# A change to a kernel

A Trainium2 kernel in raw Bass. Each change is traced through the code before it is run; then its result is given, and at the end why.

## The inputs

From the reference program:

~~~python
D_MODEL = 1024
BATCH = 1
SEQ = 256
DEPTH = 2
PLE_DIM = 256
ROPE_THETA = 500000.0
NORM_EPS = 1e-6
Q_BLOCK = 128
DA_HEADS = 4
DA_DQK = 64
DA_DV = 2 * DA_DQK
DA_ROT = DA_DQK // 4
SSD_HEADS = 8
SSD_HEADDIM = 64
SSD_DINNER = SSD_HEADS * SSD_HEADDIM
SSD_GROUPS = 2
SSD_DSTATE = 128
SSD_CONV = 4
SSD_CHUNK = 128
SSD_CONV_DIM = SSD_DINNER + 2 * SSD_GROUPS * SSD_DSTATE
GLA_HEADS = 4
GLA_DK = 64
GLA_DV = 128
GLA_GATE_RANK = 16
GLA_GATE_NORMALIZER = 16.0
GLA_CHUNK = 64
DA_WIDTH = DA_HEADS * DA_DV
GLA_WIDTH = GLA_HEADS * GLA_DV
MIX_WIDTH = DA_WIDTH + SSD_DINNER + GLA_WIDTH
D_FF = -(-8 * D_MODEL // (3 * 256)) * 256
IN_SIZES = (
    DA_HEADS * 2 * DA_DQK,
    DA_HEADS * 2 * DA_DQK,
    DA_WIDTH,
    SSD_DINNER,
    SSD_CONV_DIM,
    SSD_HEADS,
    GLA_HEADS * GLA_DK,
    GLA_HEADS * GLA_DK,
    GLA_WIDTH,
    GLA_WIDTH,
    GLA_GATE_RANK,
)
IN_COLS = sum(IN_SIZES)
IN_SPLITS = tuple(int(v) for v in np.cumsum(IN_SIZES)[:-1])
DEPTH_2 = 1
def setup_inputs(seed=0):
    out = dict(first_inputs(seed))
    for name, value in second_inputs(seed + 1).items():
        if name != "x":
            out[name + "_2"] = value
    return out
def setup_inputs(seed=0):
    import zlib
    import numpy as np
    out = dict(_drawn_inputs(seed))
    spreads = {}
    factors = {'da_q_norm': 3.383,
     'da_k_norm': 4.221,
     'da_lambda_q1': 2.843,
     'da_sub_norm': 3.709,
     'ssd_norm': 2.718,
     'gla_b_gate': 5.251,
     'gla_norm': 3.696,
     'norm1_g_2': 3.499,
     'hg_lower_bounds_2': 3.283,
     'hg_norm_g_2': 5.91,
     'conv_b_2': 3.985,
     'lru_b_r_2': 8.0,
     'lru_b_i_2': 7.051,
     'norm2_g_2': 3.295,
     'b_group_2': 4.441,
     'b_router_2': 5.323,
     'final_g_2': 2.818}
    for name, (base, spread) in spreads.items():
        noise = np.random.default_rng([zlib.crc32(name.encode()), seed]).standard_normal(out[name].shape)
        drawn = base * np.exp(spread * noise) if base else spread * noise
        out[name] = __import__('jax').numpy.asarray(drawn.astype(out[name].dtype))
    for name, factor in factors.items():
        out[name] = (out[name] * factor).astype(out[name].dtype)
    return out
~~~

## The kernel

This version passes the check below. Parts that the changes do not touch are left out, as marked.

~~~python
import math
from contextlib import ExitStack
import concourse.bass as bass
from concourse import mybir
import numpy as np
F32 = mybir.dt.float32
I32 = mybir.dt.int32
ACT = mybir.ActivationFunctionType
ALU = mybir.AluOpType
AX = mybir.AxisListType
P = 128
D = 1024
KD = D // P
SEQ = 256
# ... lines 15 to 17 left out
SLOT = 4096
NB = 3
NPS = 8
DA_H, DQK, DV, ROT = 4, 64, 128, 16
ROPE_THETA = 500000.0
SSD_H, SSD_P, SSD_N, SSD_G, CONV = 8, 64, 128, 2, 4
# ... lines 24 to 27 left out
KM = MIX // P
COL = dict(q=0, k=512, v=1024, z=1536, xbc=2048, dt=3072, gq=3080, gk=3336, gv=3592, gg=4104, lr=4616)
NM = 16
NTOK = NM + SEQ
# ... lines 32 to 39 left out
NXS = 8
# ... lines 41 to 50 left out
UNITS = 12
def unit_tiles(first, last):
    return [(("unit", u), 1) for u in range(first, last + 1)]
SECOND_TILES = (
    [("m1", 4), ("hf", 4), ("hq", 2)]
    + [tile for i in range(4) for tile in ((("lx", i), 2), (("lev", i), 2))]
# ... lines 57 to 63 stand in the diff
    first, n = {}, 0
    for name, count in [("cp", 2)]:
        first[name] = n
# ... lines 67 to 75 left out
        first[name] = n
        n += count
    return first, n
TILE, N_TILES = number_tiles()
TURN_TILE, ROUTE_TILE, RANK_TILE = (TILE["m2"], TILE["m2b"]), (TILE["rt"], TILE["rtb"]), (TILE["rk"], TILE["rkb"])
ROWS1 = 58
CP1 = dict(an=0, fn=8, cw=16, cb=48, gb=56)
CP2 = dict(n1=0, lb=8, cw=16, cb=48, br=56, bi=64, lam=72)
BC1 = dict(gq=(0, 64), gk=(64, 64), lq1=(128, 64), lk1=(192, 64), lq2=(256, 64), lk2=(320, 64),
           gsub=(384, 128), dtb=(512, 8), alog=(520, 8), dsk=(528, 8), ssdn=(536, 512), glan=(1048, 128))
NBC1 = 1176
BC2 = dict(hgn=(0, 512), fin=(512, 1024), bg=(1536, 4), brt=(1540, 32))
NBC2 = 1572
# ... lines 89 to 94 stand in the diff
def first_loads(d, layer):
    w = d["w_in"][layer].rearrange("(k p) n -> p k n", p=P)
    T = lambda name: TILE[name, layer]
    out = []
    def cols(c0, n, tile):
        out.append(([(0, KD, n, w[:, :, c0:c0 + n])], ("full", tile)))
    cols(COL["q"], 512, T("q") + 1)
# ... lines 102 to 125 left out
        out.append(([(0, n, D, v[:, k:k + n, :])], ("full", last_tile) if last_tile is not None and k + n == k_chunks else ("used",)))
def second_loads(d):
    w = d["w_in_2"][0].rearrange("(k p) n -> p k n", p=P)
    out = []
    def cols(c0, tile):
        out.append(([(0, KD, 512, w[:, :, c0:c0 + 512])], ("full", tile)))
    cols(512, TILE["hf"] + 3)
    cols(0, TILE["hq"] + 1)
    cols(2048, TILE["lx", 1] + 1)
    cols(2560, TILE["lx", 3] + 1)
    cols(1024, TILE["hi", 2])
    cols(1536, TILE["hog", 1])
    for i in range(2):
# ... lines 139 to 150 stand in the diff
    LOADS = first_loads(d, 0) + first_loads(d, 1) + second_loads(d)
    n, freed = 0, []
    for _, by in LOADS:
        if by[0] == "used":
            n += 1
            freed.append(("used", n))
        else:
            freed.append(by)
    N_LOADS = len(LOADS)
    assert len(first_loads(d, 0)) == LAYER_CHUNKS
    full_at, filled = [], [0] * NB
# ... lines 162 to 164 left out
    with ExitStack() as ctx:
        def sb(name, shape, dt=F32):
            return ctx.enter_context(nc.sbuf_tensor(name, shape, dt))
        sems = {}
        def sem(name):
            if name not in sems:
                sems[name] = ctx.enter_context(nc.semaphore(name))
            return sems[name]
        ring = sb("weights", [P, NB, SLOT])
        h = sb("h", [P, NT, D])
        hmeta = sb("h_meta", [P, D])
        xT = sb("xT", [P, KM, NTOK])
        xn = sb("xn", [P, NT, D])
# ... lines 178 to 211 left out
        psum = [ctx.enter_context(nc.psum_tensor(f"bank{i}", [P, 512], F32)) for i in range(NPS)]
# ... lines 213 to 250 left out
        mflat = mix[:, :, :].rearrange("p a b -> p (a b)")
# ... lines 252 to 272 left out
        lx = c.take(KD, NTOK + CONV - 1)
        ly = c.take(KD, SEQ)
        ga = c.take(KD, SEQ)
        gb = c.take(KD, SEQ)
        og = c.take(NT, 512)
# ... lines 278 to 285 left out
        S = c.take(2, HG_H, P)
# ... lines 287 to 290 left out
        xc = c.take(KD, NTOK)
        ra = c.take(KD, NTOK)
        iu = c.take(KD, NTOK)
        th = c.take(KD, NTOK)
        def heads(v):
            return v.rearrange("p (a b) -> p a b", a=HG_H)
        spare = arena[:, 22400 - SLOT:22400]
        wlev = [heads(mflat[:, 0:1024]), heads(spare[:, 0:1024])]
        qlev = [heads(mflat[:, 1024:2048]), heads(spare[:, 1024:2048])]
        klev = [heads(mflat[:, 2048:3072]), heads(spare[:, 2048:3072])]
        ket = heads(spare[:, 3072:3584])
        kem = heads(spare[:, 3584:4096])
        gel = spare[:, 0:2048].rearrange("p (a b) -> p a b", a=KD)
# ... lines 304 to 309 stand in the diff
        yE = c.take(D)
        pickw = c.take(NT, 2 * SL)
        pickT = c.take(NT * P)
        rank = c.take(NT, NE)
        pick = c.take(NT, P)
        assert c.at <= 22400 - SLOT
        hidE = mflat[:, 128:640]
# ... lines 317 to 325 left out
        first, second = s8[:, 8:10, :], s8[:, 10:12, :]
# ... lines 327 to 339 left out
        def slot(ch, k, n, off=0):
            return ring[:, ch % NB, off:off + k * n].rearrange("p (k n) -> p k n", k=k)
# ... lines 342 to 344 left out
            def next(self, name, by=1):
                self.seen[name] = self.seen.get(name, 0) + by
                return self.seen[name]
        def psum_full(tile):
            return sem(f"psum_full{tile % NPS}")
        def psum_free(tile):
            return sem(f"psum_free{tile % NPS}")
        def fills(tile):
            return tile // NPS + 1
        def chunk_full(ch):
            return sem(f"chunk_full{ch % NB}")
        def gate_up_blocks(ch):
            v = ring[:, ch % NB, :].rearrange("p (q k n) -> p q k n", q=2, k=KD)
            return lambda i, l: v[:, :, 4 * l:4 * l + 4, P * i:P * i + P]
# ... lines 359 to 364 stand in the diff
        def x_blocks(first):
            v = xT[:, first:first + 4, NM:NTOK].rearrange("p (a l) n -> p a l n", l=2)
            return lambda i, l: v[:, :, l, P * i:P * i + P]
# ... lines 368 to 385 left out
        def _(sp):
            sp.dma_start(h[:, :, :], d["x"][0].rearrange("(t p) n -> p t n", p=P)).then_inc(sem("x_loaded"), 16)
            for ch, (parts, _) in enumerate(LOADS):
                if ch >= NB:
                    kind, at = freed[ch - NB]
                    if kind == "used":
                        sp.wait_ge(sem("chunks_used"), at)
                    else:
                        sp.wait_ge(psum_full(at), fills(at))
                for off, k, nn, src, *part in parts:
                    dst = slot(ch, k, nn, off)
                    if part:
                        dst = dst[:, :, part[0][0]:part[0][1]]
                    sp.dma_start(dst, src).then_inc(sem(f"chunk_full{ch % NB}"), 16)
# ... lines 400 to 403 left out
            def expert_load(at, c6, pair):
# ... lines 405 to 408 left out
                sp.dma_start(expert_slot[at], v).then_inc(sem(f"expert_chunk{at}"), 16)
            def chunk_used(n, c6):
                if c6 < 2:
                    sp.wait_ge(sem("gate_full"), n + 1)
                elif c6 < 4:
                    sp.wait_ge(sem("up_full"), n + 1)
                else:
                    sp.wait_ge(sem("y_full"), n * 2 + 2)
            def ring_free(q):
                kind, at = freed[N_LOADS - NB + q]
                if kind == "used":
# ... lines 420 to 426 stand in the diff
            sp.wait_ge(sem("merged_ready"), 4)
            for i in range(2, 6):
                expert_load(i, i, 0)
# ... lines 430 to 437 left out
            for k in range(KE):
                for e in range(2):
                    i = 6 * PAIRS - 2 + e
                    sp.dma_start(expert_slot[i % NXS][:, D * k:D * k + D], wsrc[4 + e][NE - 2 + e][:, D * k:D * k + D]).then_inc(sem(f"last_down{k}"), 16)
            sp.wait_ge(sem("passes_ready"), 1)
# ... lines 443 to 451 left out
            for t in range(NT):
                sp.wait_ge(sem("xn_ready"), NT * (2 * DEPTH + 1) + t + 1)
                sp.dma_start(out[0, P * t:P * t + P, :], xn[:, t, :]).then_inc(sem("out_stored"), 16)
            sp.wait_ge(sem("out_stored"), 16 * NT)
# ... lines 456 to 531 left out
        def _(pe):
            n = Counts()
            mm = nc.tensor.matmul
            def claim(tile):
                if tile >= NPS:
                    pe.wait_ge(psum_free(tile - NPS), fills(tile - NPS))
                return psum[tile % NPS]
# ... lines 539 to 596 left out
                        ins.then_inc(sem("chunks_used"), 1)
                return ch + (k_chunks + 3) // 4
            def seven(tile, name, a, a_sum, w, w_sum, first, last):
                lhs, rhs = dict(p1=(a(0, 0), w(0, 0)), p2=(a(0, 1), w(1, 0)), p3=(a_sum(3), w(1, 1)), p4=(a(1, 1), w_sum(3)),
                                p5=(a_sum(0), w_sum(0)), p6=(a_sum(1), w_sum(1)), p7=(a_sum(2), w_sum(2)))[name]
# ... lines 602 to 613 left out
            for layer in range(DEPTH):
# ... lines 615 to 670 left out
                for i in range(3):
                    tile = T("xbT") + i
                    b = claim(tile)
                    for j in range(4 if i < 2 else 2):
                        src = cx[:, j, P * i:P * i + P] if i < 2 else cx[:, 4 + j, 0:P]
# ... lines 676 to 799 left out
                out(0, "p6", "p5", "p3").then_inc(sem("chunks_used"), 1)
# ... lines 801 to 804 left out
                out(0, "p4").then_inc(sem("sums_used"), 1)
                out(1, "p5", "p3").then_inc(sem("chunks_used"), 1)
# ... lines 807 to 813 left out
                out(1, "p7").then_inc(sem("chunks_used"), 1)
# ... lines 815 to 829 left out
                def gate_up(c, name):
                    w = gate_up_blocks(ch + c)
                    ws = lambda s_: wsum[:, c % 2, s_, :].rearrange("p (q k n) -> p q k n", q=2, k=4)
                    x = lambda l, j: xT[:, 4 * l:4 * l + 4, NM + P * j:NM + P * j + P]
                    lhs, rhs, place_ = dict(
                        p1=(w(0, 0), x(0, 0), 0), p2=(w(0, 1), x(1, 0), 1), p3=(ws(3), x(1, 1), 2), p5=(ws(0), xsum[:, 0], 3),
                        p6=(ws(1), xsum[:, 1], 4), p7=(ws(2), xsum[:, 2], 5), p4=(w(1, 1), xsum[:, 3], 6))[name]
# ... lines 837 to 894 left out
                            ins.then_inc(sem("chunks_used"), 1)
# ... lines 896 to 904 left out
                        ins.then_inc(sem("chunks_used"), 1)
# ... lines 906 to 925 left out
                        ins.then_inc(sem("chunks_used"), 1)
                gate(0, "p7").then_inc(sem("chunks_used"), 1)
# ... lines 928 to 954 left out
                    tile = TILE["lx", i] + j
# ... lines 956 to 1021 left out
            def unit_out(u):
                uc = unit_chunk[u]
                pe.wait_ge(chunk_full(uc), full_at[uc])
# ... lines 1025 to 1029 left out
                ins.then_inc(psum_full(TILE["unit", u]), 1)
# ... lines 1031 to 1047 left out
            r = ch + 2
            pe.wait_ge(chunk_full(r), full_at[r])
            for i, name in enumerate(("lr_r", "lr_i")):
                w = slot(r, LB, P, 1024 * i)
# ... lines 1052 to 1060 stand in the diff
            for m in range(KD):
                b = claim(TILE["ua"] + m // 2)
                o = 256 * (m % 2)
                for k in range(4):
                    ins = mm(b[:, o:o + 256], slot(ch, 4, D)[:, k, P * m:P * m + P], oaT[:, k, :], start=(k == 0), stop=(k == 3))
                if m % 2:
                    ins.then_inc(psum_full(TILE["ua"] + m // 2), 1)
            ch += 1
# ... lines 1069 to 1085 stand in the diff
                for half in range(2):
                    tile = TILE["wo2"] + 2 * t + half
                    b = claim(tile) if k == 0 else psum[tile % NPS]
                    ins = mm(b[:, :], mTt[:, k, P * t:P * t + P], w[:, k % 4, 512 * half:512 * half + 512], start=(k == 0), stop=(k == KD - 1))
# ... lines 1090 to 1104 left out
            def gather_first(t, q):
                pe.wait_ge(sem("first_pick_ready"), t + 1)
                for c4 in range(4):
                    ins = mm(moe_bank[2 + q][:, P * c4:P * c4 + P], xn[:, t, 512 * q + P * c4:512 * q + P * c4 + P], pick[:, t, :],
                             start=(t == 0 and c4 == 0), stop=(t == NT - 1), skip_group_check=True)
                if t == NT - 1:
                    ins.then_inc(sem("xs_full"), 1)
# ... lines 1112 to 1120 stand in the diff
                if k == 0:
                    rows_turned(0)
                if k == 2:
                    route_rows(0)
                if k == 3:
                    ins.then_inc(sem("chunks_used"), 1)
# ... lines 1127 to 1167 left out
            def landed(n, c6):
                if isinstance(n, int):
                    at, times = (6 * n + c6) % NXS, (6 * n + c6) // NXS + 1
                    if n < PAIRS - 1 or c6 < 4:
                        pe.wait_ge(sem(f"expert_chunk{at}"), 16 * times)
                else:
                    at = c6
# ... lines 1175 to 1258 left out
        def _(act):
# ... lines 1260 to 1279 left out
            for layer in range(DEPTH):
# ... lines 1281 to 1383 left out
                for t, half in ((0, 0), (0, 1), (1, 1), (1, 0)):
                    act.wait_ge(sem("gate_in"), n.next("gate_in"))
                    dst = sg[:, t, 512 * half:512 * half + 512]
# ... lines 1387 to 1392 left out
            for m in range(4):
                b = psum[(TILE["hf"] + m) % NPS]
                act.wait_ge(psum_full(TILE["hf"] + m), fills(TILE["hf"] + m))
                act.activation(fT[:, m, :], b[:, 0:NTOK], ACT.Sigmoid).then_inc(sem("f_sig"), 1)
                act.activation(kT[:, m, :], b[:, 0:NTOK], ACT.Sigmoid, scale=-1.0).then_inc(psum_free(TILE["hf"] + m), 1)
# ... lines 1398 to 1406 left out
                    tile = TILE["lx", i] + j
                    copy(lx[:, 2 * i + j, CONV - 1:], tile, psum[tile % NPS][:, 0:NTOK])
            def copy_unit(u):
                dst, func = ((ly, ACT.Copy), (ga, ACT.Sigmoid), (gb, ACT.Sigmoid))[u // 4]
                copy_pair(dst[:, 2 * (u % 4):2 * (u % 4) + 2, :], TILE["unit", u], func)
# ... lines 1412 to 1439 left out
            for name, dst, o in (("lr_r", ra, CP2["br"]), ("lr_i", iu, CP2["bi"])):
                for m in range(LB):
                    copy(dst[:, m, :], TILE[name] + m, psum[(TILE[name] + m) % NPS][:, 0:NTOK], ACT.Sigmoid, bias=cp2[:, o + m:o + m + 1])
# ... lines 1443 to 1445 left out
            act.activation(th, ra, ACT.Tanh, scale=-1.0).then_inc(sem("act_step"), 1)
            act.wait_ge(sem("act_step"), n.next("act_step"))
            act.activation(ra, ra, ACT.Exp).then_inc(sem("a_ready"), 1)
# ... lines 1449 to 1456 stand in the diff
                    copy(xT[:, 4 * half:4 * half + 4, NM + P * t:NM + P * t + P], tile,
                         psum[tile % NPS][:, :].rearrange("p (j t) -> p j t", j=4))
            act.wait_ge(sem("route_exp_asked"), 1)
# ... lines 1460 to 1480 left out
        def _(v):
            n = Counts()
            TT, TS, STT = nc.vector.tensor_tensor, nc.vector.tensor_scalar, nc.vector.scalar_tensor_tensor
            def bank(tile):
                return psum[tile % NPS]
            def rsqrt(cols, width):
                TS(st1[:, 0:cols], st1[:, 0:cols], 1.0 / width, EPS, ALU.mult, ALU.add).then_inc(sem("power_asked"), 1)
                v.wait_ge(sem("power_done"), n.next("power_done"))
            def sum_squares(t):
                nc.vector.tensor_tensor_reduce(out=xn[:, t, :], in0=h[:, t, :], in1=h[:, t, :], scale=1.0, scalar=0.0,
                                               op0=ALU.mult, op1=ALU.add, accum_out=st1[:, t:t + 1]).then_inc(sem("dve_step"), 1)
                v.wait_ge(sem("dve_step"), n.next("dve_step"))
                TS(st1[:, t:t + 1], st1[:, t:t + 1], 1.0 / D, EPS, ALU.mult, ALU.add).then_inc(sem("power_asked"), 1)
            def scaled(t):
                v.wait_ge(sem("power_done"), n.next("power_done"))
                TS(xn[:, t, :], h[:, t, :], st2[:, t:t + 1], None, ALU.mult).then_inc(sem("xn_ready"), 1)
# ... lines 1497 to 1508 left out
            def add_part(tile, t, half):
                k = tile + 2 * t + half
                dst = h[:, t, 512 * half:512 * half + 512]
# ... lines 1512 to 1514 left out
            def step():
                v.wait_ge(sem("dve_step"), n.next("dve_step"))
# ... lines 1517 to 1526 left out
                    k = self.tile("p1")
# ... lines 1528 to 1532 left out
                    TT(dst, a, b, ALU.add).then_inc(sem("dve_step"), 1)
# ... lines 1534 to 1552 left out
                TT(w_sum(0), w(0, 1), w(0, 0), ALU.subtract).then_inc(sem("dve_step"), 1)
                TT(a_sum(0), a(1, 0), a(1, 1), ALU.add).then_inc(sem("dve_step"), 1)
                v.wait_ge(sem("dve_step"), n.next("dve_step", 2))
                TT(w_sum(1), w(1, 1), w_sum(0), ALU.subtract).then_inc(sem("dve_step"), 1)
                TT(a_sum(1), a_sum(0), a(0, 0), ALU.subtract).then_inc(sem("dve_step"), 1)
                v.wait_ge(sem("dve_step"), n.next("dve_step", 2))
# ... lines 1559 to 1565 left out
                TT(s_, s_, ppv[:, t, 512 * half:512 * half + 512], ALU.mult).then_inc(sem("dve_step"), 1)
                step()
                TT(h_part(t, half), h_part(t, half), s_, ALU.add).then_inc(sem("dve_step"), 1)
# ... lines 1569 to 1574 left out
                                               op0=ALU.mult, op1=ALU.add, accum_out=part).then_inc(sem("dve_step"), 1)
                step()
                if begin:
                    TS(total, part, 1.0 / D, EPS, ALU.mult, ALU.add).then_inc(sem("dve_step"), 1)
# ... lines 1579 to 1615 left out
            for layer in range(DEPTH):
# ... lines 1617 to 1635 left out
                    nc.vector.tensor_copy(posf[:, :], pos[:, :]).then_inc(sem("dve_step"), 1)
                    v.wait_ge(sem("dve_step"), n.next("dve_step"))
                    TT(ang[:, :, :], posf[:, :].unsqueeze(2).to_broadcast([P, NT, 8]), frq[:, :].unsqueeze(1).to_broadcast([P, NT, 8]), ALU.mult).then_inc(sem("dve_step"), 1)
                    v.wait_ge(sem("dve_step"), n.next("dve_step"))
                    TS(angk[:, :, :], ang[:, :, :], 1.0 / (2 * math.pi), None, ALU.mult).then_inc(sem("dve_step"), 1)
                    v.wait_ge(sem("dve_step"), n.next("dve_step"))
                    TS(angk[:, :, :], angk[:, :, :], 12582912.0, None, ALU.add).then_inc(sem("dve_step"), 1)
                    v.wait_ge(sem("dve_step"), n.next("dve_step"))
                    TS(angk[:, :, :], angk[:, :, :], 12582912.0, None, ALU.subtract).then_inc(sem("dve_step"), 1)
                    v.wait_ge(sem("dve_step"), n.next("dve_step"))
                    for part in (6.28125, 0.0019350051879882812, 3.0199158e-07):
                        STT(ang[:, :, :], angk[:, :, :], -part, ang[:, :, :], ALU.mult, ALU.add).then_inc(sem("dve_step"), 1)
                        v.wait_ge(sem("dve_step"), n.next("dve_step"))
# ... lines 1649 to 1653 left out
                    TT(xn[:, t, :], tm[:, t, 0:1024], tm[:, t, 0:1024], ALU.mult).then_inc(sem("dve_step"), 1)
                    v.wait_ge(sem("dve_step"), n.next("dve_step"))
                    nc.vector.reduce_sum(st1[:, 16 * t:16 * t + 16], xn[:, t, :].rearrange("p (h d) -> p h d", d=DQK), axis=AX.X).then_inc(sem("dve_step"), 1)
                    v.wait_ge(sem("dve_step"), n.next("dve_step"))
# ... lines 1658 to 1660 left out
                    TT(qk[t], qk[t], st2[:, 16 * t:16 * t + 16].unsqueeze(2).to_broadcast([P, 16, DQK]), ALU.mult).then_inc(sem("dve_step"), 1)
                    v.wait_ge(sem("dve_step"), n.next("dve_step"))
                    for i, name in enumerate(("gq", "gk")):
                        TT(qk[t][:, 8 * i:8 * i + 8, :], qk[t][:, 8 * i:8 * i + 8, :],
                                bc1v(layer, name).unsqueeze(1).to_broadcast([P, 8, DQK]), ALU.mult).then_inc(sem("dve_step"), 1)
                        v.wait_ge(sem("dve_step"), n.next("dve_step"))
# ... lines 1667 to 1670 left out
                    TT(r[0], x1, c_, ALU.mult).then_inc(sem("dve_step"), 1)
                    v.wait_ge(sem("dve_step"), n.next("dve_step"))
                    TT(r[1], x2, s_, ALU.mult).then_inc(sem("dve_step"), 1)
                    v.wait_ge(sem("dve_step"), n.next("dve_step"))
                    TT(r[2], x2, c_, ALU.mult).then_inc(sem("dve_step"), 1)
                    v.wait_ge(sem("dve_step"), n.next("dve_step"))
                    TT(r[3], x1, s_, ALU.mult).then_inc(sem("dve_step"), 1)
                    v.wait_ge(sem("dve_step"), n.next("dve_step"))
                    TT(x1, r[0], r[1], ALU.subtract).then_inc(sem("dve_step"), 1)
                    v.wait_ge(sem("dve_step"), n.next("dve_step"))
# ... lines 1681 to 1691 left out
                        TS(cx[:, m, :], xbc[:, m, 0:SEQ], cpl[:, 16 + m:17 + m], cpl[:, 48 + m:49 + m], ALU.mult, ALU.add).then_inc(sem("dve_step"), 1)
                        v.wait_ge(sem("dve_step"), n.next("dve_step"))
# ... lines 1694 to 1696 left out
                def scores_in(t):
                    o = P * t
                    for hp in range(2):
                        for comp in range(2):
# ... lines 1701 to 1703 left out
                            src = bank(k)[:, :].rearrange("p (j t) -> p j t", j=2)
                            dst = sc[t][:, 2 * i:2 * i + 2, :]
# ... lines 1706 to 1967 left out
                def gate_up_sums(c):
                    ch = layer * LAYER_CHUNKS + FFN_AT + c
                    w = gate_up_blocks(ch)
                    ws = lambda s_: wsum[:, c % 2, s_, :].rearrange("p (q k n) -> p q k n", q=2, k=4)
# ... lines 1972 to 1992 left out
                def down_sums(j):
# ... lines 1994 to 1997 left out
                    ws = lambda s_: wsum[:, (FFN_CHUNKS + j) % 2, s_, 0:512 * pairs].rearrange("p (a n) -> p a n", a=pairs)
# ... lines 1999 to 2005 left out
                def gate_up_out(c):
                    tile = T("ffn") + 4 * c - 2
                    part = lambda i: bank(tile + i // 2)[:, 256 * (i % 2):256 * (i % 2) + 256].rearrange("p (q n) -> p q n", q=2)
                    p1, p2, p3, p5, p6, p7, p4 = [part(i) for i in range(7)]
                    c11, c12, c21, c22 = [gu[:, c % 2, i, :, P * j:P * j + P] for i in range(2) for j in range(2)]
                    u2, u3, u4 = [us[:, i, :].rearrange("p (q n) -> p q n", q=2) for i in range(3)]
                    v.wait_ge(sem("p1_copied"), n.next("p1_copied"))
                    p1 = p1s[c % 2].rearrange("p (q n) -> p q n", q=2)
# ... lines 2014 to 2154 left out
            def level_out(i):
                for t in range(NT):
                    k = TILE["lev", i] + t
                    v.wait_ge(psum_full(k), fills(k))
                    src = bank(k)[:, :].rearrange("p (h l) -> p h l", h=4)
# ... lines 2160 to 2199 left out
            nc.vector.tensor_copy(S[:, 0], bank(k)[:, :].rearrange("p (h d) -> p h d", h=4)).then_inc(psum_free(k), 1)
# ... lines 2201 to 2203 left out
            for hh in range(HG_H):
                STT(S[:, 1, hh, :], S[:, 0, hh, :], wlev[1][:, hh, P - 1:P], bank(k)[:, P * hh:P * hh + P], ALU.mult, ALU.add).then_inc(sem("dve_step"), 1)
                v.wait_ge(sem("dve_step"), n.next("dve_step"))
            v.sem_inc(psum_free(k), 1)
            level_out(7)
            v.sem_inc(sem("inter_ready"), 1)
            def lru_conv(m0, m1):
                for i in range(m0 // 2, m1 // 2):
                    for j in range(2):
                        v.wait_ge(psum_free(TILE["lx", i] + j), fills(TILE["lx", i] + j))
                for m in range(m0, m1):
                    TS(xc[:, m, :], lx[:, m, 0:NTOK], cp2[:, 16 + m:17 + m], cp2[:, 48 + m:49 + m], ALU.mult, ALU.add).then_inc(sem("dve_step"), 1)
                    v.wait_ge(sem("dve_step"), n.next("dve_step"))
                    for j in range(1, CONV):
                        STT(xc[:, m, :], lx[:, m, j:j + NTOK], cp2[:, 16 + 8 * j + m:17 + 8 * j + m], xc[:, m, :], ALU.mult, ALU.add).then_inc(sem("dve_step"), 1)
                        v.wait_ge(sem("dve_step"), n.next("dve_step"))
            lru_conv(0, 6)
            for t in range(NT):
                k = TILE["ho"] + t
                v.wait_ge(psum_full(k), fills(k))
                nc.vector.tensor_copy(oa[:, t, :], bank(k)[:, :]).then_inc(psum_free(k), 1)
# ... lines 2225 to 2232 left out
            for t in range(NT):
# ... lines 2234 to 2241 left out
                TT(oa[:, t, :], oa[:, t, :], og[:, t, :], ALU.mult).then_inc(sem("dve_step"), 1)
                v.wait_ge(sem("dve_step"), n.next("dve_step"))
            v.sem_inc(sem("oa_ready"), 1)
            for t in range(NT):
                k = TILE["oaT"] + t
                v.wait_ge(psum_full(k), fills(k))
                nc.vector.tensor_copy(oaT[:, :, P * t:P * t + P], bank(k)[:, :].rearrange("p (j t) -> p j t", j=4)).then_inc(psum_free(k), 1)
# ... lines 2249 to 2254 stand in the diff
            v.wait_ge(sem("dve_step"), n.next("dve_step"))
            TS(gel, gel, 0.044715, 1.0, ALU.mult, ALU.add).then_inc(sem("dve_step"), 1)
            v.wait_ge(sem("dve_step"), n.next("dve_step"))
# ... lines 2258 to 2270 left out
            TT(ra, ra, lam8.unsqueeze(2).to_broadcast([P, 8, NTOK]), ALU.mult).then_inc(sem("loga_ready"), 1)
            v.wait_ge(sem("loga_ready"), n.next("loga_ready"))
            TT(xc, xc, iu, ALU.mult).then_inc(sem("dve_step"), 1)
# ... lines 2274 to 2276 left out
            v.wait_ge(sem("dve_step"), n.next("dve_step"))
            v.wait_ge(sem("a_ready"), n.next("a_ready"))
            TT(iu, ra, ra, ALU.mult).then_inc(sem("dve_step"), 1)
# ... lines 2280 to 2309 stand in the diff
                    v.wait_ge(psum_full(k), fills(k))
                    TT(xn[:, t, :].rearrange("p (k j) -> p k j", k=KD)[:, :, 64 * half:64 * half + 64],
                       h[:, t, 512 * half:512 * half + 512].rearrange("p (j k) -> p k j", k=KD),
                       bank(k)[:, :].rearrange("p (j k) -> p k j", k=KD), ALU.add).then_inc(sem("m2_ready"), 1)
                v.wait_ge(sem("m2_ready"), n.next("m2_ready", 2))
                add_part(TILE["wo2"], t, 0)
# ... lines 2316 to 2318 left out
                TS(st1[:, t:t + 1], st1[:, t:t + 1], 1.0 / D, EPS, ALU.mult, ALU.add).then_inc(sem("power_asked"), 1)
                add_part(TILE["wo2"], t, 1)
            def first_max(val, w, mx, hot, at):
# ... lines 2322 to 2326 left out
                nc.vector.tensor_reduce(at, eq, AX.X, ALU.min).then_inc(sem("dve_step"), 1)
                v.wait_ge(sem("dve_step"), n.next("dve_step"))
                TS(hot, order[:, 0:w], at, None, ALU.is_equal).then_inc(sem("dve_step"), 1)
                v.wait_ge(sem("dve_step"), n.next("dve_step"))
            def choice(t):
# ... lines 2332 to 2339 left out
                TS(penalty[:, t, :], group[:, t, :], 3e38, 3e38, ALU.mult, ALU.subtract).then_inc(sem("dve_step"), 1)
# ... lines 2341 to 2345 left out
                STT(masked[:, t, :], first[:, t, :], -3e38, masked[:, t, :], ALU.mult, ALU.add).then_inc(sem("dve_step"), 1)
                v.wait_ge(sem("dve_step"), n.next("dve_step"))
                first_max(masked[:, t, :], NE, sm[:, 4:5], second[:, t, :], sm[:, 5:6])
                TT(chosen[:, t, :], first[:, t, :], second[:, t, :], ALU.add).then_inc(sem("chosen_ready"), 1)
            def ranks(t):
# ... lines 2351 to 2353 left out
                TT(rank[:, t, :], bank(k)[:, 0:NE], chosen[:, t, :], ALU.mult).then_inc(sem("dve_step"), 1)
# ... lines 2355 to 2467 left out
            for half in range(2):
                for t in range(NT):
                    v.wait_ge(sem("sum_done"), NT * half + t + 1)
                    dst = h[:, t, 512 * half:512 * half + 512]
# ... lines 2472 to 2501 left out
~~~

## The check

Each version is built for the chip and then run in the instruction-level simulator with its race detector on. The run must end, and the outputs must be finite and agree with the reference within bounds. A version can fail by a data race, a semaphore race, a deadlock, NaN or inf, wrong values, a read of memory that it has not written, or a refusal by the build. The simulator fills memory that was never written with NaN and refuses most reads of bytes that still belong to an earlier tile. The race detector takes semaphore waits and drains, with what follows from them, as order. Queue order serves between TensorE's matmuls and transposes, except in the row-tile case below; on another engine it does not order a compute instruction's write after an earlier compute instruction's read, whatever the distance. It also counts as data races, when nothing orders them, two engines on one PSUM bank and 32-partition quadrant, reads included; two matmuls from different row tiles of one tiling mode into one bank and quadrant; and two Pool instructions in which different Q7 cores both read or both write the same 16 partitions, the cores being counted from each operand's start partition. A wait on an engine's compute instruction covers its earlier compute instructions. Most reads of SBUF or PSUM bytes last written under another tensor's name are refused, padding included.

## Change 1, to the kernel above

~~~diff
--- before.py
+++ after.py
@@ -57,7 +57,7 @@
     + [(("hi", 0), 1), (("lev", 4), 2), (("hi", 1), 1), (("lev", 5), 2), ("hkm", 1), ("hk0", 1), (("hi", 2), 1), (("lev", 6), 2),
        (("hog", 0), 1), ("hsm", 1), ("hs0", 1), (("lev", 7), 2), (("hog", 1), 1)]
     + unit_tiles(0, 0) + [("ho", 2)] + unit_tiles(1, 2) + [("oaT", 2)] + unit_tiles(3, 3) + [("lr_r", 8), ("lr_i", 8)]
-    + unit_tiles(4, 11) + [("ua", 4), ("ub", 4), ("wo2", 4),
+    + unit_tiles(4, 5) + [(("u7", c), 4) for c in range(3)] + [("ua", 4), (("u7", 3), 4), (("u7", 4), 4), ("wo2", 4),
        ("m2", 2), ("rt", 1), ("rk", 1), ("m2b", 2), ("rtb", 1), ("rkb", 1)]
 )
 def number_tiles():
@@ -89,6 +89,7 @@
 FFN_CHUNKS, DOWN_CHUNKS = KF // 2, (KF + 3) // 4
 OUT_AT, GATE_AT = 10, 10 + KM // 4 + KF // 2 + (KF + 3) // 4 + 1
 FFN_AT, DOWN_AT, LAYER_CHUNKS = 10 + KM // 4, 10 + KM // 4 + KF // 2, 10 + KM // 4 + KF // 2 + (KF + 3) // 4 + 1 + KD // 4
+UNIT_ORDER = ("p1", "p2", "p6", "p7", "p4", "p5", "p3")
 SEVEN = dict(p2=0, p1=1, p6=2, p5=3, p3=4, p7=5, p4=6)
 def lambda_init(layer):
     return 0.8 - 0.6 * math.exp(-0.3 * layer)
@@ -139,12 +140,13 @@
         cols(3072 + 512 * i, TILE["unit", 2 * i + 1])
     r = [(0, LB, P, d["lru_w_r_2"][0].rearrange("n i j -> i n j")), (1024, LB, P, d["lru_w_i_2"][0].rearrange("n i j -> i n j"))]
     out.append((r, ("full", TILE["lr_i"] + 7)))
-    for i in range(2, UNITS // 2):
-        cols(3072 + 512 * i, TILE["unit", 2 * i + 1])
+    cols(3072 + 512 * 2, TILE["unit", 5])
+    for i in range(3):
+        cols(3072 + 512 * (3 + i), TILE["u7", i] + 2)
     rows(out, d["w_up_a_2"][0], 4, TILE["ua"] + 3)
     v = d["w_up_b_2"][0].rearrange("(k p) n -> p k n", p=P)
     out.append(([(0, 4, D, v[:, 0:4, :])], ("used",)))
-    out.append(([(0, 4, D, v[:, 4:8, :])], ("full", TILE["ub"] + 3)))
+    out.append(([(0, 4, D, v[:, 4:8, :])], ("full", TILE["u7", 4] + 2)))
     rows(out, d["w_out_2"][0], KD, TILE["wo2"] + 3)
     return out
 def program(nc, d, out):
@@ -304,6 +306,13 @@
         oaT = mflat[:, 0:1024].rearrange("p (a b) -> p a b", a=4)
         mTt = mflat[:, 1024:3072].rearrange("p (a b) -> p a b", a=KD)
         oa = xn[:, 0, :].rearrange("p (a b) -> p a b", a=NT)
+        flat = lambda v: v.rearrange("p a b -> p (a b)")
+        unit_xsum = [flat(v)[:, 0:2048].rearrange("p (s k n) -> p s k n", s=4, k=4) for v in (lx, xc)]
+        unit_wsum = [[v.rearrange("p (m k n) -> p m k n", m=2, k=4) for v in buffers] for buffers in (
+            (spare[:, 2048:3072], spare[:, 3072:4096], flat(og), xn[:, 1, :]),
+            (spare[:, 0:1024], spare[:, 1024:2048], xn[:, 0, :], hmeta[:, :]))]
+        unit_p1 = [mflat[:, 1024:1280], mflat[:, 1280:1536], mflat[:, 1024:1280], flat(iu)[:, 0:256], flat(iu)[:, 256:512]]
+        unit_us = [v.rearrange("p (s m n) -> p s m n", s=3, m=2) for v in (mflat[:, 1536:2304], flat(iu)[:, 512:1280])]
         early_slot = arena[:, 22400 - SLOT:22400]
         arena_slots = arena[:, 0:4 * SLOT].rearrange("p (a b) -> p a b", a=4)
         c = Carve(4 * SLOT)
@@ -359,6 +368,15 @@
         def down_blocks(ch, pairs):
             v = slot(ch, 2 * pairs, D).rearrange("p (a l) n -> p a l n", l=2)
             return lambda l, j: v[:, :, l, 512 * j:512 * j + 512]
+        def unit_blocks(c, first):
+            if c < 3:
+                return lambda i, l: slot(first + c, KD, 512)[:, 4 * l:4 * l + 4, 256 * i:256 * i + 256].rearrange("p k (m n) -> p m k n", m=2)
+            o = 512 * (c - 3)
+            return lambda i, l: slot(first + 4 + l, 4, D)[:, :, o + 256 * i:o + 256 * i + 256].rearrange("p k (m n) -> p m k n", m=2)
+        def unit_x(c):
+            src = xT if c < 3 else th
+            return lambda l, j: src[:, 4 * l:4 * l + 4, NM + P * j:NM + P * j + P]
+        UNIT_AT = N_LOADS - 8
         MIX_AT = (8, 0, 4)
         def out_sums(j):
             return lambda s_: wsum[:, j % 2, s_, :].rearrange("p (a n) -> p a n", a=2)
@@ -420,7 +438,7 @@
                     sp.wait_ge(sem("chunks_used"), at)
                 else:
                     sp.wait_ge(psum_full(at), fills(at))
-            sp.wait_ge(sem("lru_ready"), 1)
+            sp.wait_ge(psum_full(TILE["u7", 4] + 3), fills(TILE["u7", 4] + 3))
             expert_load(0, 0, 0)
             ring_free(0)
             expert_load(1, 1, 0)
@@ -1052,9 +1070,32 @@
                 for m in range(LB):
                     b = claim(TILE[name] + m)
                     mm(b[:, 0:NTOK], w[:, m, :], xc[:, m, :], start=True, stop=True).then_inc(psum_full(TILE[name] + m), 1)
-            for u in range(4, UNITS):
+            for u in range(4, 6):
                 unit_out(u)
             ch += UNITS // 2 + 1
+            def unit_seven(c, *names):
+                w, x, xs = unit_blocks(c, UNIT_AT), unit_x(c), unit_xsum[c // 3]
+                ws = unit_wsum[c % 2]
+                for name in names:
+                    if name in ("p6", "p7", "p3"):
+                        pe.wait_ge(sem("unit_sums"), n.next("unit_sums"))
+                    if name == "p6" and c % 3 == 0:
+                        pe.wait_ge(sem("unit_xsums"), n.next("unit_xsums"))
+                    lhs, rhs = dict(p1=(w(0, 0), x(0, 0)), p2=(w(0, 1), x(1, 0)), p3=(ws[3], x(1, 1)), p4=(w(1, 1), xs[:, 3]),
+                                    p5=(ws[0], xs[:, 0]), p6=(ws[1], xs[:, 1]), p7=(ws[2], xs[:, 2]))[name]
+                    at = UNIT_ORDER.index(name)
+                    tile = TILE["u7", c] + at // 2
+                    b = claim(tile) if at % 2 == 0 else psum[tile % NPS]
+                    o = 256 * (at % 2)
+                    for m in range(2):
+                        for k in range(4):
+                            ins = mm(b[:, o + P * m:o + P * m + P], lhs[:, m, k, :], rhs[:, k, :], start=(k == 0), stop=(k == 3))
+                    if at % 2 or at == 6:
+                        ins.then_inc(psum_full(tile), 1)
+                return ins
+            for c in range(3):
+                pe.wait_ge(chunk_full(UNIT_AT + c), full_at[UNIT_AT + c])
+                unit_seven(c, *UNIT_ORDER)
             for i in range(2):
                 pe.wait_ge(psum_free(TILE["oaT"] + i), fills(TILE["oaT"] + i))
             pe.wait_ge(chunk_full(ch), full_at[ch])
@@ -1069,17 +1110,10 @@
             pe.wait_ge(sem("lru_ready"), n.next("lru_ready"))
             for part in range(2):
                 pe.wait_ge(chunk_full(ch + part), full_at[ch + part])
-                for m in range(KD):
-                    tile = TILE["ub"] + m // 2
-                    b = claim(tile) if part == 0 and m % 2 == 0 else psum[tile % NPS]
-                    o = 256 * (m % 2)
-                    for k in range(4):
-                        ins = mm(b[:, o:o + 256], slot(ch + part, 4, D)[:, k, P * m:P * m + P], th[:, 4 * part + k, NM:NTOK],
-                                 start=(part == 0 and m % 2 == 0 and k == 0), stop=(part == 1 and k == 3), skip_group_check=True)
-                    if part and m % 2:
-                        ins.then_inc(psum_full(tile), 1)
-                if part == 0:
-                    ins.then_inc(sem("chunks_used"), 1)
+            unit_seven(3, *UNIT_ORDER)
+            unit_seven(4, "p1", "p2")
+            unit_seven(4, "p6").then_inc(sem("chunks_used"), 1)
+            unit_seven(4, "p7", "p4", "p5", "p3")
             ch += 2
             def out_rows(t, k):
                 w = slot(ch + k // 4, 4, D)
@@ -1112,9 +1146,12 @@
             for k in range(KD):
                 if k % 4 == 0:
                     pe.wait_ge(chunk_full(ch + k // 4), full_at[ch + k // 4])
-                if k % 2 == 0:
+                if k == 0:
                     pe.wait_ge(sem("merged_ready"), n.next("merged_ready"))
+                if k == 4:
+                    pe.wait_ge(sem("merged_ready"), n.next("merged_ready", 2))
                 out_rows(0, k)
+            pe.wait_ge(sem("merged_ready"), n.next("merged_ready"))
             pe.wait_ge(sem("wrt_ready"), 1)
             for k in range(KD):
                 ins = out_rows(1, k)
@@ -1449,8 +1486,20 @@
             copy_unit(4)
             act.wait_ge(sem("sq_ready"), n.next("sq_ready"))
             act.activation(th, th, ACT.Sqrt).then_inc(sem("sq_done"), 1)
-            for u in range(5, UNITS):
-                copy_unit(u)
+            copy_unit(5)
+            def unit_p1_copy(c):
+                tile = TILE["u7", c]
+                act.wait_ge(psum_full(tile), fills(tile))
+                act.activation(unit_p1[c], psum[tile % NPS][:, 0:256], ACT.Copy).then_inc(sem("unit_p1_copied"), 1)
+            def unit_sigmoid(c):
+                dst = (ga[:, 4:8, :], gb[:, 0:4, :], gb[:, 4:8, :])[c]
+                act.wait_ge(sem("unit_ready"), n.next("unit_ready"))
+                act.activation(dst, dst, ACT.Sigmoid).then_inc(sem("unit_gates"), 1)
+            unit_p1_copy(0)
+            unit_p1_copy(1)
+            for c in range(3):
+                unit_sigmoid(c)
+                unit_p1_copy(2 + c)
             for t in range(NT):
                 for half in range(2):
                     tile = TURN_TILE[t] + half
@@ -2249,6 +2298,57 @@
             TT(wrt[:, :, :], wrt[:, :, :], g2c[:, :].unsqueeze(2).to_broadcast([P, KD, NG + NE]), ALU.mult).then_inc(sem("wrt_ready"), 1)
             lru_conv(6, KD)
             v.sem_inc(sem("xc_ready"), 1)
+            def unit_x_sums(i):
+                x, xs = unit_x(3 * i), unit_xsum[i]
+                TT(xs[:, 0], x(0, 1), x(0, 0), ALU.subtract).then_inc(sem("dve_step"), 1)
+                step()
+                TT(xs[:, 1], x(1, 1), xs[:, 0], ALU.subtract).then_inc(sem("dve_step"), 1)
+                step()
+                TT(xs[:, 2], x(1, 1), x(0, 1), ALU.subtract).then_inc(sem("dve_step"), 1)
+                TT(xs[:, 3], x(1, 0), xs[:, 1], ALU.subtract).then_inc(sem("unit_xsums"), 1)
+                v.wait_ge(sem("dve_step"), n.next("dve_step"))
+            def unit_w_sums(c):
+                w, ws = unit_blocks(c, UNIT_AT), unit_wsum[c % 2]
+                for ch in ((UNIT_AT + c,) if c < 3 else (UNIT_AT + 4, UNIT_AT + 5)):
+                    v.wait_ge(chunk_full(ch), full_at[ch])
+                TT(ws[0], w(1, 0), w(1, 1), ALU.add).then_inc(sem("dve_step"), 1)
+                step()
+                TT(ws[1], ws[0], w(0, 0), ALU.subtract).then_inc(sem("unit_sums"), 1)
+                TT(ws[2], w(0, 0), w(1, 0), ALU.subtract).then_inc(sem("unit_sums"), 1)
+                v.wait_ge(sem("unit_sums"), n.next("unit_sums", 2))
+                TT(ws[3], w(0, 1), ws[1], ALU.subtract).then_inc(sem("unit_sums"), 1)
+                n.next("unit_sums")
+            def unit_results(c, dst, ready):
+                tile = TILE["u7", c]
+                part = lambda i: bank(tile + i // 2)[:, 256 * (i % 2):256 * (i % 2) + 256].rearrange("p (m n) -> p m n", m=2)
+                p1, p2, p6, p7, p4, p5, p3 = [part(i) for i in range(7)]
+                p1 = unit_p1[c].rearrange("p (m n) -> p m n", m=2)
+                u2, u3, u4 = [unit_us[c // 3][:, i] for i in range(3)]
+                c11, c12, c21, c22 = [dst[:, 2 * i:2 * i + 2, P * j:P * j + P] for i in range(2) for j in range(2)]
+                v.wait_ge(sem("unit_p1_copied"), c + 1)
+                TT(c11, p1, p2, ALU.add).then_inc(psum_free(tile), 1)
+                v.wait_ge(psum_full(tile + 1), fills(tile + 1))
+                TT(u2, p1, p6, ALU.add).then_inc(sem("dve_step"), 1)
+                step()
+                TT(u3, u2, p7, ALU.add).then_inc(sem("dve_step"), 1)
+                step()
+                v.wait_ge(psum_full(tile + 2), fills(tile + 2))
+                TT(c21, u3, p4, ALU.add).then_inc(sem("dve_step"), 1)
+                step()
+                v.wait_ge(psum_free(tile), fills(tile))
+                ready(0)
+                TT(u4, u2, p5, ALU.add).then_inc(psum_free(tile + 2), 1)
+                v.wait_ge(psum_free(tile + 2), fills(tile + 2))
+                TT(c22, u4, p7, ALU.add).then_inc(psum_free(tile + 1), 1)
+                v.wait_ge(psum_full(tile + 3), fills(tile + 3))
+                TT(c12, u4, p3, ALU.add).then_inc(psum_free(tile + 3), 1)
+                for i in (1, 3):
+                    v.wait_ge(psum_free(tile + i), fills(tile + i))
+                ready(1)
+            def unit_done(j):
+                if j:
+                    v.sem_inc(sem("unit_ready"), 1)
+            unit_x_sums(0)
             for u in range(4):
                 v.wait_ge(psum_free(TILE["unit", u]), fills(TILE["unit", u]))
             TT(gel, ly, ly, ALU.mult).then_inc(sem("dve_step"), 1)
@@ -2280,30 +2380,42 @@
             v.wait_ge(sem("dve_step"), n.next("dve_step"))
             STT(th, iu, 1.0, th, ALU.add, ALU.mult).then_inc(sem("sq_ready"), 1)
             v.wait_ge(sem("sq_ready"), n.next("sq_ready"))
+            unit_w_sums(0)
             v.wait_ge(sem("sq_done"), n.next("sq_done"))
             TT(xc, xc, th, ALU.mult).then_inc(sem("dve_step"), 1)
             v.wait_ge(sem("dve_step"), n.next("dve_step"))
+            unit_w_sums(1)
             for m in range(KD):
                 nc.vector.tensor_tensor_scan(th[:, m, :], ra[:, m, :], xc[:, m, :], 0.0, ALU.mult, ALU.add).then_inc(sem("dve_step"), 1)
                 v.wait_ge(sem("dve_step"), n.next("dve_step"))
+            unit_results(0, ga[:, 4:8, :], unit_done)
             STT(th[:, :, NM:], th[:, :, NM:], 0.5, ly, ALU.mult, ALU.mult).then_inc(sem("lru_ready"), 1)
             v.wait_ge(sem("lru_ready"), n.next("lru_ready"))
+            unit_w_sums(2)
+            unit_results(1, gb[:, 0:4, :], unit_done)
+            unit_x_sums(1)
+            unit_results(2, gb[:, 4:8, :], unit_done)
+            unit_w_sums(3)
+            for i in range(2):
+                u = TILE["unit", 4 + i]
+                v.wait_ge(psum_free(u), fills(u))
             for i in range(4):
+                if i == 2:
+                    v.wait_ge(sem("unit_gates"), 1)
                 k = TILE["ua"] + i
                 v.wait_ge(psum_full(k), fills(k))
-                u = TILE["unit", 4 + i]
-                v.wait_ge(psum_free(u), fills(u))
                 TT(ga[:, 2 * i:2 * i + 2, :], ga[:, 2 * i:2 * i + 2, :], bank(k)[:, :].rearrange("p (m t) -> p m t", m=2), ALU.mult).then_inc(psum_free(k), 1)
                 v.wait_ge(psum_free(k), fills(k))
-            for i in range(4):
-                k = TILE["ub"] + i
-                v.wait_ge(psum_full(k), fills(k))
-                u = TILE["unit", 8 + i]
-                v.wait_ge(psum_free(u), fills(u))
-                TT(gb[:, 2 * i:2 * i + 2, :], gb[:, 2 * i:2 * i + 2, :], bank(k)[:, :].rearrange("p (m t) -> p m t", m=2), ALU.mult).then_inc(psum_free(k), 1)
-                v.wait_ge(psum_free(k), fills(k))
-                TT(mTt[:, 2 * i:2 * i + 2, :], ga[:, 2 * i:2 * i + 2, :], gb[:, 2 * i:2 * i + 2, :], ALU.add).then_inc(sem("merged_ready"), 1)
+            unit_w_sums(4)
+            v.wait_ge(sem("unit_gates"), 3)
+            def merge(e, j):
+                at = lambda x: x[:, 4 * e:4 * e + 4, P * j:P * j + P]
+                TT(at(mTt), at(mTt), at(gb), ALU.mult).then_inc(sem("dve_step"), 1)
+                step()
+                TT(at(mTt), at(mTt), at(ga), ALU.add).then_inc(sem("merged_ready"), 1)
                 v.wait_ge(sem("merged_ready"), n.next("merged_ready"))
+            for e in range(2):
+                unit_results(3 + e, mTt[:, 4 * e:4 * e + 4, :], lambda j: merge(e, j))
             def rows_merged(t):
                 for half in range(2):
                     k = TILE["wo2"] + 2 * t + half
~~~

### Trace

1. Hunks in order.
 - Tile list: units 6..11 and `ub` go. `("u7", c)` takes 4 tiles for c=0..4, with `ua` between c=2 and c=3.
 - `UNIT_ORDER` is added.
 - `second_loads`: the chunk for units 4, 5 keeps its rule. Three chunks are freed by `TILE["u7", i] + 2`, and the second `w_up_b_2` chunk by `("u7", 4) + 2`.
 - Buffers: sums and temporaries are placed in `lx`, `xc`, `spare`, `og`, `xn`, `hmeta`, `mflat` and `iu`.
 - Helpers: `unit_blocks`, `unit_x`, `UNIT_AT`.
 - SP: the first expert load waits on `u7,4 + 3`.
 - PE: `unit_seven`, the new `merged_ready` waits, and a moved `chunks_used`.
 - ACT: p1 copies and deferred sigmoids.
 - DVE: sums, results and merge.

2. Is the algebra right? With A=w and B=x, ws0=A21+A22, ws1=ws0-A11, ws2=A11-A21, ws3=A12-ws1. Also xs0=B12-B11, xs1=B22-xs0, xs2=B22-B12, xs3=B21-xs1. Then c11=p1+p2, u2=p1+p6, c21=u2+p7+p4, u4=u2+p5, c22=u4+p7 and c12=u4+p3. Expanding c21 leaves A21·B11+A22·B21, so the signs are right.

3. Are the chunks indexed properly? The last loads are three unit chunks, one `ua` (4 row chunks), two `ub` and two `wo2`, which is 8. So `UNIT_AT` is the c=0 chunk, +3 is `ua`, and +4 and +5 are the K halves of `w_up_b_2`. `first + 4 + l` selects them correctly. Destinations: c=0 covers old units 6, 7 (`ga[:, 4:8]`), c=1 `gb[:, 0:4]`, c=2 `gb[:, 4:8]`.

4. PSUM banks. Each product is 2×128 fp32 columns, so two fit a 2 KiB bank. p3 is alone in tile+3, and `at == 6` signals it. ACT reads p1 after `psum_full(tile)`, and DVE reads p2 of that bank only after `unit_p1_copied >= c + 1`, so the two readers never meet. c11 frees tile, u4 frees tile+2 after p4 was read and `step()` passed, c22 frees tile+1, c12 frees tile+3. Each bank is freed once, and DVE has at most one PSUM tensor input per instruction.

5. `unit_sums` counts. Per c, DVE adds 1 on ws1, 1 on ws2 and 1 on ws3. PE consumes one before each of p6, p7 and p3. For c=0 these are 1, 2, 3, for c=2 they are 7, 8, 9, and for c=4 they are 13, 14, 15. DVE advances by 2 and then 1, so the counts agree. `unit_xsums` is waited for at c=0 and c=3, values 1 and 2, matching the two DVE increments.

6. Ring release for c=0. Chunk `UNIT_AT` is freed by `psum_full(TILE["u7", 0] + 2)`. That tile holds positions 4 and 5, p4 and p5. PE reached p5 having waited `unit_sums >= 1` and `>= 2`, which are ws1 and ws2. The third wait belongs to p3, issued after p5. Does anything before p5 cover `TT(ws[3], w(0, 1), ws[1], ALU.subtract)`? That instruction reads the ring chunk directly and is issued by DVE after its own wait for 2. PE's claim of tile+2 waits on `lr_i + 4`, freed by ACT, and says nothing about it.

7. Follow SP. Load `UNIT_AT + 3` runs `sp.wait_ge(psum_full(at), fills(at))` and then writes 4×1024 floats over the slot of `UNIT_AT`. Slot view w(0,1) is rows 4..7, columns 0..255, offsets within 2048..4095, so the bytes overlap. Ordered before the DMA is PE through p5 and DVE through ws2, but not ws3. DVE's read and the DMA's write are unordered. The Trainium skill's architecture overview says engines are independent and synchronise only through semaphores, so likely timing (ws3 finishing while p6 to p5 run) supplies no order.

8. The same question at c=1 and c=2: `u7,1 + 2` releases its chunk to load +4, and `u7,2 + 2` to load +5. Both lack the ws3 wait (values 6 and 9). The exposure repeats on each.

9. c=4 and `chunks_used`. The increment sits on `unit_seven(4, "p6")`, after PE waited only for 13 (ws1). `TT(ws[2], w(0, 0), w(1, 0), ALU.subtract)` reads chunk +4 as increment 14. Load `UNIT_AT + 7` waits on that `chunks_used` and overwrites chunk +4. This is a second hole. Chunk +5, freed at `u7,4 + 2`, again misses ws3, which reads w(0,1) from it.

10. Sum buffers. Does c=2 overwrite sums that PE still reads for c=0? `unit_w_sums(2)` follows `unit_results(0)`, which waited `psum_full(tile + 3)`, the end of p3. c=3 follows results 1 and c=4 follows results 2, so reuse is ordered. `xc` is reused for the second x sums after the scans, each of which is waited for. Lines showing the last use of `hmeta` are left out.

11. ACT temporaries: `unit_p1[2]` reuses the bytes of `unit_p1[0]`. ACT copies it after `unit_sigmoid(0)` waits for `unit_ready` 1, raised after c=0's results are all waited for. `unit_p1[3]` in `iu` follows `unit_ready` 2, long after `iu` was last used by DVE.

12. Merge order is (e0,j0), (e0,j1), (e1,j0), (e1,j1). PE needs token half 0: k=0..3 waits for 1, k=4 for 3, and the second token half for 4. SP's `merged_ready` 4 still arrives.

13. Progress. u7,2 claims u7,0's banks, freed by `unit_results(0)`, which needs only c=0 products. `ua` claims u7,1's, freed before `unit_results(2)`. `unit_w_sums(3)` needs chunk +5, released by p5 of c=2. `unit_w_sums(4)` needs no new chunk. No cycle appears. How `moe_bank` is numbered is in left-out lines.

14. Weighing. Values, counts and progress hold in the printed lines. The earliest fault is DVE's ws3 read of chunk `UNIT_AT` against SP's load of `UNIT_AT + 3`, unordered on every schedule for a detector that follows semaphores. It is repeated for c=1 and c=2, then ws2 on chunk +4. The forecast is a data race in the weights ring. The remaining doubt is whether the detector credits increments that had already arrived when PE waited.

Verdict before the run: it fails with a data race (chance of passing: 17 in 100).

### Result

The version failed with a data race.

~~~text
RaceCondition: Single-core race (core 0)
WRITE(weights) without proper synchronization with prior op READ(weights) which is DVE instruction #1181, but this WRITE is only synchronized with DVE instructions through #1180. The current op is SDMA packets on HWDGE queue of SP (qSPDynamicHW) engines 0,1,2,3,4,5,6,7,8,9,10,11,12,13,14,15 (#105 on engine 0).
Prior Instruction I-9526 : DVE TensorTensor wait:S[unit_sums]>=2 out=[dt.float32@xn_set+1024:[[2048, 128], [1, 1024]]] in=[dt.float32@weights_set+6144:[[12288, 128], [128, 2], [512, 4], [1, 128]], dt.float32@arena_set+21376:[[22400, 128], [1, 1024]]] op=AluOpType.subtract  update:S[unit_sums]++1
Current Instruction I-234 :  SP DMACopy wait:S[psum_full4]>=46 out=[dt.float32@weights_set+4096:[[12288, 128], [1024, 4], [1, 1024]]] in=[dt.float32@in_w_up_a_2_set:[[1024, 128], [131072, 4], [1, 1024]]] queue=qSPDynamicHW mode=Copy oob_is_err=True cce_op=AluOpType.bypass single_packet=False ant_dge_precooked=True  update:S[chunk_full1]+=16
~~~

## Trying a fix

Steps 6 to 9 found this. The message's DVE #1181 is `ws[3]` of c=0, reading slot 1 after `unit_sums` 2; the DMA of `w_up_a_2` waits only for p5. Release must follow p3, which waits for `ws[3]`; chunk +4 needs p7's wait, for `ws[2]`.

~~~diff
--- before.py
+++ after.py
@@ -143,9 +143,9 @@
     cols(3072 + 512 * 2, TILE["unit", 5])
     for i in range(3):
-        cols(3072 + 512 * (3 + i), TILE["u7", i] + 2)
+        cols(3072 + 512 * (3 + i), TILE["u7", i] + 3)
     rows(out, d["w_up_a_2"][0], 4, TILE["ua"] + 3)
     v = d["w_up_b_2"][0].rearrange("(k p) n -> p k n", p=P)
     out.append(([(0, 4, D, v[:, 0:4, :])], ("used",)))
-    out.append(([(0, 4, D, v[:, 4:8, :])], ("full", TILE["u7", 4] + 2)))
+    out.append(([(0, 4, D, v[:, 4:8, :])], ("full", TILE["u7", 4] + 3)))
     rows(out, d["w_out_2"][0], KD, TILE["wo2"] + 3)
     return out
@@ -1113,6 +1113,6 @@
             unit_seven(3, *UNIT_ORDER)
             unit_seven(4, "p1", "p2")
-            unit_seven(4, "p6").then_inc(sem("chunks_used"), 1)
-            unit_seven(4, "p7", "p4", "p5", "p3")
+            unit_seven(4, "p6", "p7", "p4").then_inc(sem("chunks_used"), 1)
+            unit_seven(4, "p5", "p3")
             ch += 2
             def out_rows(t, k):
~~~

The tile+3 signal comes after PE's third `unit_sums` wait, so every DVE read precedes the refill; p4 follows the wait for 14 and carries no other increment. No count changes. p3 needs only chunks already loaded, so the later release closes no cycle. The remaining risk is a second fault behind left-out lines: the last use of `hmeta`, or bank numbers shifted by the longer tile list. Chance of passing: 77 in 100.

The patched version passed the check.

The run confirms the patched version passes in the simulator; it was not run on a chip. The patch cures the fault. Three refills now wait for p3. The rule asks only that they follow `ws[3]` and PE's last direct read of the chunk, in p4; p3 serves because it comes after p4 and PE waits for `ws[3]` before it. Chunk +4's refill waits for p4: p7 already follows the wait for `ws[2]`, but its last matmul carries the `psum_full` increment. The second edit adds no needed order: chunk +5 was never exposed, since SP already waited for `psum_full(TILE["u7", 4] + 3)` before refilling it.

## Why change 1 failed

A DMA may refill a slot only after the last read by any engine. The Trainium skill's architecture overview says that engines run in parallel and synchronise only through semaphores, so PE's signal carries a DVE read only if PE first waited, directly or through a chain of waits, for that read or for a later DVE instruction. Before the change PE's matmuls were the printed readers of these chunks, and the releasing signal sat on the last of them. A chip is exposed too: a late ws3 would read `w_up_a_2` bytes.

The trace in hindsight. The forecast was right. Steps 6 and 7 decided it. Step 9's last sentence is false where it counts chunk +5 as exposed to ws3. `ring_free(0)` does name `u7,4 + 2`, but SP has by then waited for `psum_full(TILE["u7", 4] + 3)`, and p3 in that tile follows PE's wait for 15, which is ws3. Step 14's doubt is settled: the detector does not credit ws3 without a wait for it. Step 8's repeats for c=1 and c=2 (values 6 and 9) and step 9's hole on chunk +4 (p6 waits for 13, ws2 is 14) hold in the code but were not reported by the failing run; the patched version closes them too, though no run tested them alone. Steps 10 and 13 left `hmeta` and `moe_bank` to left-out lines; the patched version keeps both uses and passed.

To carry over. When a second engine starts reading a ring slot that a DMA refills on another engine's signal, check that every such read, the last one included, is ordered before the DMA by waits: through that signal, or through another wait that the issuing engine has passed, as for chunk +5.
